# Tail of the decoder step: split processing of the last expert pair, sum of squares of the last rows moved to the Vector engine, and a packed store of those rows

A Trainium2 kernel in raw Bass, reviewed for correctness before it was run.

## The reference

~~~python
import math
import jax, jax.numpy as jnp
from jax import lax
import numpy as np
D_MODEL = 1024
BATCH = 1
SEQ = 256
DEPTH = 2
DEC_BATCH = 8
DEC_SEQ = 4
PAST_LEN = 2048
PAGE_SIZE = 128
CHUNK = 128
A_GROUPS = 8
A_GROUP_DIM = 128
D_A = A_GROUPS * A_GROUP_DIM
D_B = D_MODEL
CONV_W = 31
N_MEM = 256
M_HEADS = 4
M_HEAD_DIM = 256
D_M = M_HEADS * M_HEAD_DIM
PEER_HEADS = 8
PEER_KEY_DIM = 128
PEER_HALF = PEER_KEY_DIM // 2
N_KEYS = 128
N_EXPERTS = N_KEYS * N_KEYS
PEER_TOPK = 16
PEER_BLOCK = 256
EPS = 1e-6
SPLITS = [D_A, 2 * D_A, 2 * D_A + D_B, 2 * D_A + 2 * D_B, 2 * D_A + 2 * D_B + D_M,
          2 * D_A + 2 * D_B + D_M + D_MODEL, 2 * D_A + 2 * D_B + D_M + 2 * D_MODEL]
D_IN = 2 * D_A + 2 * D_B + D_M + 3 * D_MODEL
kernel_name = 'hybrid_sgu_conformer_peer_decoder_step'
def _rmsnorm(x, g):
    xf = x.astype(jnp.float32)
    y = xf * lax.rsqrt(jnp.mean(xf * xf, axis=-1, keepdims=True) + EPS)
    return (y * g.astype(jnp.float32)).astype(x.dtype)
def _layernorm(x, g, b):
    xf = x.astype(jnp.float32)
    mu = jnp.mean(xf, axis=-1, keepdims=True)
    var = jnp.mean(jnp.square(xf - mu), axis=-1, keepdims=True)
    y = (xf - mu) * lax.rsqrt(var + EPS)
    return (y * g.astype(jnp.float32) + b.astype(jnp.float32)).astype(x.dtype)
def _spatial_gate(u, v, ws, bs, ln_g, ln_b):
    n, t, _ = u.shape
    L = min(t, CHUNK)
    nc = t // L
    vn = _layernorm(v, ln_g, ln_b)
    vc = vn.reshape(n, nc, L, A_GROUPS, A_GROUP_DIM)
    w = jnp.tril(ws[:, :L, :L])
    s = jnp.einsum('gts,ncsgd->nctgd', w, vc) + bs[:, :L].T[None, None, :, :, None]
    return u * s.reshape(n, t, D_A), vn
def _causal_depthwise(x_ext, w, b):
    y = lax.conv_general_dilated(x_ext, w[:, None, :], (1,), 'VALID',
                                 dimension_numbers=('NWC', 'WIO', 'NWC'),
                                 feature_group_count=x_ext.shape[-1])
    return y + b
def _mem_attend(q, mk, mv):
    n, t, _ = q.shape
    qh = q.reshape(n, t, M_HEADS, M_HEAD_DIM)
    s = jnp.einsum('nthd,nmhd->nhtm', qh, mk).astype(jnp.float32) * (M_HEAD_DIM ** -0.5)
    p = jax.nn.softmax(s, axis=-1).astype(q.dtype)
    o = jnp.einsum('nhtm,nmhd->nthd', p, mv)
    return o.reshape(n, t, D_M)
def _mixing_sublayer(x, mem_k, mem_v, conv_past, w):
    xn = _rmsnorm(x, w['norm_mix_g'])
    h = xn @ w['w_in']
    u_a, v_a, val_b, gate_b, q_m, gl_a, gl_b, gl_m = jnp.split(h, SPLITS, axis=-1)
    y_a, vn = _spatial_gate(jax.nn.gelu(u_a, approximate=False), jax.nn.gelu(v_a, approximate=False),
                            w['a_ws'], w['a_bs'], w['a_ln_g'], w['a_ln_b'])
    glu = val_b * jax.nn.sigmoid(gate_b)
    ext = jnp.concatenate([conv_past, glu], axis=1)
    new_conv = ext[:, -(CONV_W - 1):]
    c = _causal_depthwise(ext, w['b_conv_w'], w['b_conv_b'])
    y_b = jax.nn.silu(_layernorm(c, w['b_ln_g'], w['b_ln_b']))
    y_m = _mem_attend(q_m, mem_k, mem_v)
    merged = (jax.nn.sigmoid(gl_a) * (y_a @ w['w_o_a'])
              + jax.nn.sigmoid(gl_b) * (y_b @ w['w_o_b'])
              + jax.nn.sigmoid(gl_m) * (y_m @ w['w_o_m']))
    return x + merged @ w['w_out'], vn, new_conv
def _peer(xn, wq, keys, u_tab, v_tab):
    n, t, d = xn.shape
    n_tok = n * t
    n_blk = -(-n_tok // PEER_BLOCK)
    pad = n_blk * PEER_BLOCK - n_tok
    xt = jnp.pad(xn.reshape(n_tok, d), ((0, pad), (0, 0))).reshape(n_blk, PEER_BLOCK, d)
    def block(xb):
        q = (xb @ wq).reshape(PEER_BLOCK, PEER_HEADS, 2, PEER_HALF)
        s = jnp.einsum('bhpk,hpnk->bhpn', q, keys)
        v1, i1 = lax.top_k(s[:, :, 0], PEER_TOPK)
        v2, i2 = lax.top_k(s[:, :, 1], PEER_TOPK)
        cand = (v1[..., :, None] + v2[..., None, :]).reshape(PEER_BLOCK, PEER_HEADS, PEER_TOPK * PEER_TOPK)
        cv, ci = lax.top_k(cand, PEER_TOPK)
        e1 = jnp.take_along_axis(i1, ci // PEER_TOPK, axis=-1)
        e2 = jnp.take_along_axis(i2, ci % PEER_TOPK, axis=-1)
        eid = e1 * N_KEYS + e2
        g = jax.nn.softmax(cv.astype(jnp.float32), axis=-1).astype(xb.dtype)
        hid = jax.nn.gelu(jnp.einsum('bd,bhkd->bhk', xb, u_tab[eid]), approximate=False)
        return jnp.einsum('bhk,bhkd->bd', g * hid, v_tab[eid])
    y = lax.map(block, xt)
    return y.reshape(n_blk * PEER_BLOCK, d)[:n_tok].reshape(n, t, d)
def setup_inputs(seed: int = 0) -> dict:
    key = jax.random.key(seed)
    ks = iter(jax.random.split(key, 40))
    f32 = jnp.float32
    def nrm(shape, scale):
        return jax.random.normal(next(ks), shape, f32) * scale
    def gain(shape):
        return 1.0 + 0.05 * jax.random.normal(next(ks), shape, f32)
    return {
        'x_prompt': nrm((BATCH, SEQ, D_MODEL), 1.0),
        'x_sample': nrm((DEC_BATCH, DEC_SEQ, D_MODEL), 1.0),
        'mem_prompt': nrm((BATCH, N_MEM, D_MODEL), 1.0),
        'cache_mem_k': nrm((DEPTH, DEC_BATCH, N_MEM, M_HEADS, M_HEAD_DIM), 1.0),
        'cache_mem_v': nrm((DEPTH, DEC_BATCH, N_MEM, M_HEADS, M_HEAD_DIM), 1.0),
        'state_conv': nrm((DEPTH, DEC_BATCH, CONV_W - 1, D_B), 0.5),
        'norm_mix_g': gain((DEPTH, D_MODEL)),
        'w_in': nrm((DEPTH, D_MODEL, D_IN), D_MODEL ** -0.5),
        'a_ln_g': gain((DEPTH, D_A)),
        'a_ln_b': nrm((DEPTH, D_A), 0.02),
        'a_ws': nrm((DEPTH, A_GROUPS, CHUNK, CHUNK), 0.5 * CHUNK ** -0.5),
        'a_bs': gain((DEPTH, A_GROUPS, CHUNK)),
        'b_conv_w': nrm((DEPTH, CONV_W, D_B), CONV_W ** -0.5),
        'b_conv_b': nrm((DEPTH, D_B), 0.02),
        'b_ln_g': gain((DEPTH, D_B)),
        'b_ln_b': nrm((DEPTH, D_B), 0.02),
        'mem_norm_g': gain((DEPTH, D_MODEL)),
        'w_mem_k': nrm((DEPTH, D_MODEL, D_M), D_MODEL ** -0.5),
        'w_mem_v': nrm((DEPTH, D_MODEL, D_M), D_MODEL ** -0.5),
        'w_o_a': nrm((DEPTH, D_A, D_MODEL), D_A ** -0.5),
        'w_o_b': nrm((DEPTH, D_B, D_MODEL), D_B ** -0.5),
        'w_o_m': nrm((DEPTH, D_M, D_MODEL), D_M ** -0.5),
        'w_out': nrm((DEPTH, D_MODEL, D_MODEL), 0.5 * D_MODEL ** -0.5),
        'norm_ffn_g': gain((DEPTH, D_MODEL)),
        'peer_wq': nrm((DEPTH, D_MODEL, PEER_HEADS * PEER_KEY_DIM), D_MODEL ** -0.5),
        'peer_keys': nrm((DEPTH, PEER_HEADS, 2, N_KEYS, PEER_HALF), PEER_HALF ** -0.5),
        'peer_u': nrm((DEPTH, N_EXPERTS, D_MODEL), D_MODEL ** -0.5),
        'peer_v': nrm((DEPTH, N_EXPERTS, D_MODEL), (PEER_HEADS * PEER_TOPK) ** -0.5),
        'final_norm_g': gain((D_MODEL,)),
    }
def reference(x_prompt, x_sample, mem_prompt, cache_mem_k, cache_mem_v, state_conv,
              norm_mix_g, w_in, a_ln_g, a_ln_b, a_ws, a_bs, b_conv_w, b_conv_b, b_ln_g, b_ln_b,
              mem_norm_g, w_mem_k, w_mem_v, w_o_a, w_o_b, w_o_m, w_out,
              norm_ffn_g, peer_wq, peer_keys, peer_u, peer_v, final_norm_g):
    xp, xs = x_prompt, x_sample
    n_p, n_mem = mem_prompt.shape[0], mem_prompt.shape[1]
    mk_p, mv_p, conv_p, conv_s, chunk_v_s = [], [], [], [], []
    for l in range(DEPTH):
        lw = {'norm_mix_g': norm_mix_g[l], 'w_in': w_in[l], 'a_ln_g': a_ln_g[l], 'a_ln_b': a_ln_b[l],
              'a_ws': a_ws[l], 'a_bs': a_bs[l], 'b_conv_w': b_conv_w[l], 'b_conv_b': b_conv_b[l],
              'b_ln_g': b_ln_g[l], 'b_ln_b': b_ln_b[l], 'w_o_a': w_o_a[l], 'w_o_b': w_o_b[l],
              'w_o_m': w_o_m[l], 'w_out': w_out[l]}
        mem_n = _rmsnorm(mem_prompt, mem_norm_g[l])
        kp = (mem_n @ w_mem_k[l]).reshape(n_p, n_mem, M_HEADS, M_HEAD_DIM)
        vp = (mem_n @ w_mem_v[l]).reshape(n_p, n_mem, M_HEADS, M_HEAD_DIM)
        zero_past = jnp.zeros((xp.shape[0], CONV_W - 1, D_B), xp.dtype)
        xp, _, cp = _mixing_sublayer(xp, kp, vp, zero_past, lw)
        xp = xp + _peer(_rmsnorm(xp, norm_ffn_g[l]), peer_wq[l], peer_keys[l], peer_u[l], peer_v[l])
        xs, vns, cs = _mixing_sublayer(xs, cache_mem_k[l], cache_mem_v[l], state_conv[l], lw)
        xs = xs + _peer(_rmsnorm(xs, norm_ffn_g[l]), peer_wq[l], peer_keys[l], peer_u[l], peer_v[l])
        mk_p.append(kp)
        mv_p.append(vp)
        conv_p.append(cp)
        conv_s.append(cs)
        chunk_v_s.append(vns)
    y_prompt = _rmsnorm(xp, final_norm_g)
    y_sample = _rmsnorm(xs, final_norm_g)
    new_mem_k_prompt = jnp.stack(mk_p)
    new_mem_v_prompt = jnp.stack(mv_p)
    new_conv_prompt = jnp.stack(conv_p)
    new_conv_sample = jnp.stack(conv_s)
    new_chunk_v_sample = jnp.stack(chunk_v_s)
    return (y_prompt, y_sample, new_mem_k_prompt, new_mem_v_prompt, new_conv_prompt, new_conv_sample, new_chunk_v_sample)
_drawn_inputs = setup_inputs
def setup_inputs(seed=0):
    import zlib
    import numpy as np
    out = dict(_drawn_inputs(seed))
    spreads = {}
    factors = {'a_ln_b': 2.787,
     'a_bs': 4.172,
     'b_conv_b': 4.812,
     'b_ln_g': 3.731,
     'b_ln_b': 8.0,
     'norm_ffn_g': 3.812}
    for name, (base, spread) in spreads.items():
        noise = np.random.default_rng([zlib.crc32(name.encode()), seed]).standard_normal(out[name].shape)
        drawn = base * np.exp(spread * noise) if base else spread * noise
        out[name] = __import__('jax').numpy.asarray(drawn.astype(out[name].dtype))
    for name, factor in factors.items():
        out[name] = (out[name] * factor).astype(out[name].dtype)
    return out
~~~

## The kernel before

This version passed the check below.

Parts that the change does not touch are left out, as marked.

~~~python
from contextlib import ExitStack
import numpy as np
import concourse.bass as bass
from concourse import mybir
F32 = mybir.dt.float32
U32 = mybir.dt.uint32
ALU = mybir.AluOpType
ACT = mybir.ActivationFunctionType
AX = mybir.AxisListType
P = 128
DEPTH = 2
D = 1024
KB = D // P
T_S = 32
NSEQ, DSEQ = 8, 4
TILES = 3
CONV_W = 31
PAST = CONV_W - 1
M = 256
HEADS, HD = 4, 256
EPS = 1e-6
PH, NK, TOPK = 8, 128, 16
NEXP = NK * NK
NEG = -3.0e38
PORTIONS = 2 * DEPTH
COLS = (P, P + T_S)
TB = ((0,), (1, 2))
GROUPS = (4, 5)
STEPS = (8, 10)
FIRST = [sum(STEPS[i % 2] for i in range(m)) for m in range(PORTIONS + 1)]
NSTEP = FIRST[PORTIONS]
PAIRS = 8
SLOTS = 5
SCORE_SLOTS = 10
GROUP = []
# ... lines 36 to 47 left out
EARLY = [(1, "glu", i) for i in range(4)]
KEPT = [("va", 3)]
ITEMS = [it for m in range(PORTIONS) for it in items(m) if it not in EARLY and it[1] != "keys" and it[1:] not in KEPT]
ITEM = {it: n for n, it in enumerate(ITEMS)}
RING = 4
WKIND = [("glu", 8), ("mk", 4), ("mv", 4), ("q", 4), ("va", 4), ("ua", 4), ("mg", 24), ("mw", 24), ("out", 4), ("wq", 4)]
GATE, OWN = (0, 4, 8, 10, 16, 18), (2, 6, 12, 14, 20, 22)
WROW = {}
# ... lines 56 to 58 left out
NW = len(WROW)
PER = dict(
# ... lines 61 to 73 left out
RUN = ("ids", "cmax", "gexp", "scaled", "dots", "gel", "diag", "v_used", "xrep", "xadd")
# ... lines 75 to 118 left out
PLACE = []
# ... lines 120 to 126 left out
LEAD, TAIL = 2, 10
DENSE = ("glu", "mk", "mv", "q", "O", "va", "ua", "sg", "mg", "gt", "pr", "mt", "out")
TURN = []
# ... lines 130 to 139 left out
def reach(m, u):
    last = PAIRS * STEPS[(m - 1) % 2] - TAIL
    place = PLACE[m % 2]
    if u >= last:
# ... lines 144 to 147 left out
def stepper(work):
    head = [next(work, None)]
    def upto(limit):
        while head[0] is not None and head[0] <= limit:
            head[0] = next(work, None)
    return upto
def build(nc, x_in, consts_in, mem_in, cache_in, state_in, w_in, small_in, vecs_in, fing_in, ws_in, wss_in,
          keys_in, uv_in, y_out, memk_out, memv_out, convp_out, convs_out, vn_out):
    with ExitStack() as ctx:
        def sb(name, shape, dt=F32):
            return ctx.enter_context(nc.sbuf_tensor(name, shape, dt))
        def sem(name):
            return ctx.enter_context(nc.semaphore(name))
        S = {name: sem("s_" + name) for name in tuple(PER) + RUN}
        w_landed = [sem(f"w_landed{i}") for i in range(RING)]
        uv_landed = [sem(f"uv_landed{i}") for i in range(SLOTS)]
        x_landed = [sem(f"x_landed{t}") for t in range(TILES)]
        early_landed = [sem(f"early_landed{i}") for i in range(len(EARLY))]
        kept_landed = [sem(f"kept_landed{i}") for i in range(len(KEPT))]
        keys_landed = sem("keys_landed")
        consts_landed, small_landed = sem("consts_landed"), sem("small_landed")
        mem_landed, state_landed, ws_landed = sem("mem_landed"), sem("state_landed"), sem("ws_landed")
        k_stored, v_stored, k_landed, v_landed = sem("k_stored"), sem("v_stored"), sem("k_landed"), sem("v_landed")
        fing_landed, y_rows = sem("fing_landed"), sem("y_rows")
        spread_landed = sem("spread_landed")
        conv_stored, vn_stored, y_stored = sem("conv_stored"), sem("vn_stored"), sem("y_stored")
        sq_y, ms_y, rt_y, one_set = sem("sq_y"), sem("ms_y"), sem("rt_y"), sem("one_set")
        pe_last, u_landed = sem("pe_last"), sem("u_landed")
        uv_region = sb("uv", [P, 2 * SLOTS * 2 * D])
        uvbuf = [uv_region[:, 2 * D * i:2 * D * (i + 1)] for i in range(2 * SLOTS)]
        ring_region = sb("ring", [P, RING * 2 * D])
        ring = [ring_region[:, 2 * D * i:2 * D * (i + 1)] for i in range(RING)]
        kept_region = sb("kept", [P, len(KEPT) * 2 * D])
        kept = [kept_region[:, 2 * D * i:2 * D * (i + 1)] for i in range(len(KEPT))]
        keys_buf = sb("keys", [P, D])
        x = sb("x", [P, TILES, D])
        consts = sb("consts", [P, 2 * P + 32 + 16])
        ident, ones = consts[:, 0:P], consts[:, P:2 * P]
        fold = consts[:, 2 * P:2 * P + 32]
        iota16 = consts[:, 2 * P + 32:2 * P + 48]
        small = sb("small", [P, KB * CONV_W + 5 * KB])
# ... lines 189 to 191 left out
        BS, LN_G, LN_B, FFN_G = (slice(32 * i, 32 * i + KB) for i in range(4))
# ... lines 193 to 204 left out
        rb_mem = merged_flat[:, 0:M]
        ext_p = sb("ext_p", [P, KB, PAST + P])
        ext_s_flat = sb("ext_s", [P, KB * NSEQ * (PAST + DSEQ)])[:, :]
        ext_s = ext_s_flat.rearrange("p (c n t) -> p c n t", c=KB, n=NSEQ)
        memT = ext_s_flat[:, 0:KB * M].rearrange("p (c t) -> p c t", c=KB)
# ... lines 210 to 240 left out
        pick_k = ab_f
        eid_f, gexp, gate, hid, gel = cut(16), cut(16), cut(32), cut(32), cut(32)
        gsum, grec, ncmax = cut(1), cut(1), cut(1)
        diag = sb("diag", [P, 4, 2, 32])
        gated_fold = sb("gated_fold", [P, 2 * PAIRS, 32])
        stat = sb("stat", [P, 60])
        ssq, msq, rt, rstd = (stat[:, 3 * i:3 * i + 3] for i in range(4))
# ... lines 248 to 250 left out
        one, root_one = stat[:, 50:51], stat[:, 51:52]
        x_last, fing_last, y_last, fold_last = (phase[:, 3 * D + 256 * i:3 * D + 256 * (i + 1)] for i in range(4))
        fold_last = fold_last[:, 0:P]
        ssq_last, msq_last, rt_last, rstd_last = (stat[:, 52 + i:53 + i] for i in range(4))
# ... lines 255 to 261 left out
        bank = [ctx.enter_context(nc.psum_tensor(f"bank{i}", [P, 512], F32)) for i in range(8)]
# ... lines 263 to 266 left out
        ROWS = (P, T_S)
# ... lines 268 to 287 left out
        def _(sp):
# ... lines 289 to 319 left out
            for m in range(PORTIONS):
# ... lines 321 to 329 left out
                for n, it in enumerate(items(m)):
# ... lines 331 to 340 left out
                    if p == 1 and n == 8:
                        sp.wait_ge(S["pe_xt"], at("pe_xt", m, 3))
                        sp.wait_ge(S["pe_sc"], at("pe_sc", m, 0))
                        sp.wait_ge(k_stored, 16 * (l + 1))
                        sp.dma_start(phase[:, 0:2 * D], memk_out[rows_l, :]).then_inc(k_landed, 16)
                    load(*it)
                    kind, i = it[1:]
                    if p == 1 and (kind, i) == ("q", 3):
                        sp.wait_ge(S["glu"], at("glu", m, 8))
                        sp.dma_start(convp_out[rows_l, :].rearrange("p (c t) -> p c t", c=KB),
                                     ext_p[:, :, P:P + PAST]).then_inc(conv_stored, 16)
                        sp.dma_start(convs_out[rows_l, :], ext_s_flat).then_inc(conv_stored, 16)
                    if p == 0 and (kind, i) == ("mv", 2):
                        sp.wait_ge(S["kt"], at("kt", m, 4))
                        sp.dma_start(memk_out[rows_l, :], phase[:, 0:2 * D]).then_inc(k_stored, 16)
                    if p == 0 and (kind, i) == ("va", 3):
                        sp.wait_ge(S["vm"], at("vm", m, 4))
                        sp.dma_start(memv_out[rows_l, :], phase[:, 2 * D:4 * D]).then_inc(v_stored, 16)
                    if m == 0 and (kind, i) == ("mv", 0):
                        for to, rows in ((ln_rows[0], LN_G), (ln_rows[1], LN_B), (bs_rows, BS)):
# ... lines 361 to 365 left out
                    if p == 0 and (kind, i) == ("out", 0):
                        sp.wait_ge(S["pe_sgu"], at("pe_sgu", m + 1, 0))
                        sp.dma_start(phase[:, 2 * D:4 * D], memv_out[rows_l, :]).then_inc(v_landed, 16)
                    if (kind, i) == (("mg", 2), ("ck", 5))[p]:
                        sp.wait_ge(S["pe_o"], at("pe_o", m, 4))
# ... lines 371 to 374 left out
                    if p and (kind, i) == ("ua", 1):
                        sp.wait_ge(S["ln_done"], at("ln_done", m, 2))
                        sp.dma_start(vn_out[T_S * l:T_S * (l + 1), :], vn[1]).then_inc(vn_stored, 16)
            sp.wait_ge(S["pe_sc"], at("pe_sc", PORTIONS, 0))
            sp.dma_start(fing, fing_in).then_inc(fing_landed, 16)
            sp.wait_ge(y_rows, 1)
            sp.dma_start(y_out[:, 0:D], y_rows_buf[0]).then_inc(y_stored, 16)
            sp.wait_ge(y_rows, 2)
            sp.dma_start(y_out[0:T_S, 2 * D:3 * D], y_rows_buf[2]).then_inc(y_stored, 16)
            sp.wait_ge(y_rows, 3)
            sp.dma_start(y_out[0:96, D:2 * D], y_rows_buf[1][0:96]).then_inc(y_stored, 16)
            sp.wait_ge(y_rows, 4)
            for q in range(4):
                sp.dma_start(y_out[96:P, D + 256 * q:D + 256 * (q + 1)], y_last[32 * q:32 * (q + 1)]).then_inc(y_stored, 16)
            sp.wait_ge(k_stored, DEPTH * 16)
            sp.wait_ge(v_stored, DEPTH * 16)
            sp.wait_ge(conv_stored, DEPTH * 32)
            sp.wait_ge(vn_stored, DEPTH * 16)
            sp.wait_ge(y_stored, 16 * (TILES + 4))
        @block.gpsimd
        def _(pool):
            def gather(t):
                s, k, b = t // PAIRS, t % PAIRS, t % SLOTS
                pool.wait_ge(S["ids"], s + 1)
                if t == 2:
                    pool.wait_ge(S["pe_xt"], at("pe_xt", 1, 3))
                if t in (3, 4):
                    pool.wait_ge(S["pe_glu"], at("pe_glu", 1, 4 * (t - 2)))
                if t >= SLOTS:
                    pool.wait_ge(S["v_used"], t - SLOTS + 1)
                if t == PAIRS * NSTEP - 1:
                    for half, landed_half in ((0, u_landed), (1, uv_landed[b])):
                        for i in range(2):
                            nc.gpsimd.indirect_dma_start(
                                out=uvbuf[2 * b + i][:, D * half:D * (half + 1)], out_offset=None, in_=uv_in.rearrange("e (h d) -> (e h) d", h=2),
                                in_offset=bass.IndirectOffsetOnAxis(ap=ids_last[:, 2 * half + i:2 * half + i + 1], axis=0),
                            ).then_inc(landed_half, 16)
                    return
                for i in range(2):
                    c = 16 * (s % 2) + 2 * k + i
                    nc.gpsimd.indirect_dma_start(
                        out=uvbuf[2 * b + i], out_offset=None, in_=uv_in,
                        in_offset=bass.IndirectOffsetOnAxis(ap=ids[:, c:c + 1], axis=0),
                    ).then_inc(uv_landed[b], 16)
            def mixing(m):
                l, p = m // 2, m % 2
                place = PLACE[p]
                yield place["tr"]
                if m:
                    pool.wait_ge(S["conv"], at("conv", m, 0))
                if p == 0:
                    if m:
                        pool.wait_ge(conv_stored, 32 * l)
                    nc.gpsimd.memset(ext_p[:, :, 0:PAST], 0.0).then_inc(S["head"], 1)
                else:
                    pool.wait_ge(S["glu"], at("glu", m, 0))
                    nc.gpsimd.tensor_copy(ext_p[:, :, 0:PAST], ext_p[:, :, P:P + PAST]).then_inc(S["head"], 1)
                if p:
                    yield place["va1"]
# ... lines 434 to 448 left out
            first(PLACE[1]["tr"])
            for t in range(SLOTS):
                gather(t)
            for m in range(PORTIONS):
                mix = first if m == 0 else stepper(mixing(m + 1)) if m + 1 < PORTIONS else None
                for u in range(PAIRS * STEPS[m % 2]):
                    t = PAIRS * FIRST[m] + u
                    if t + SLOTS < PAIRS * NSTEP:
                        gather(t + SLOTS)
                    if mix:
                        mix(reach(m + 1, u - 1))
        @block.scalar
        def _(act):
            def A(out, in_, func, name, bias=0.0, scale=1.0, accum=None):
                ins = nc.scalar.activation(out, in_, func, bias=bias, scale=scale, **({} if accum is None else {"accum_out": accum}))
                return ins.then_inc(S[name], 1)
            def norm_rows(m):
                if m >= 2:
                    act.wait_ge(S["pe_sc"], at("pe_sc", m, 0))
                for i, t in enumerate(TB[m % 2]):
                    r = ROWS[i]
                    act.wait_ge(x_landed[t], 16)
                    if m >= 2:
                        act.wait_ge(S["xadd"], sum(GROUPS[j % 2] for j in range(m - 1)))
                    A((xr_first if m == 1 else xr_own)[i], x[0:r, t], ACT.Square, "sq", accum=ssq[0:r, t:t + 1])
                for i, t in enumerate(TB[m % 2]):
                    r = ROWS[i]
                    act.wait_ge(S["ms"], at("ms", m, i + 1))
                    A(rt[0:r, t:t + 1], msq[0:r, t:t + 1], ACT.Sqrt, "rt")
            def mixing(m):
# ... lines 479 to 658 left out
                if p == 0:
# ... lines 660 to 672 left out
                    for i in range(2):
                        yield place[f"mt{i}"]
                        act.wait_ge(S["pe_mt"], at("pe_mt", m, i + 1))
                        A(yMA[:, 4 * i:4 * i + 4, 0:P], dense(m, f"mt{i}")[:, :].rearrange("p (k t) -> p k t", k=4), ACT.Copy, "mt")
                else:
                    yield from gates(0, 8)
# ... lines 679 to 689 left out
                for i, t in enumerate(tiles):
                    r = ROWS[i]
                    act.wait_ge(S["xo"], at("xo", m, 4))
                    A(xnf[i], x[0:r, t], ACT.Square, "sq_f", accum=ssq[0:r, t:t + 1])
                for i, t in enumerate(tiles):
                    r = ROWS[i]
# ... lines 696 to 698 left out
                for i in range(2):
                    act.wait_ge(S["pe_xt2"], at("pe_xt2", m, i + 1))
                    A(xnT[:, 4 * i:4 * i + 4, 0:P], turn[i][:, :].rearrange("p (k t) -> p k t", k=4), ACT.Copy, "xnt2")
                if p:
                    act.wait_ge(S["pe_xt2"], at("pe_xt2", m, 3))
                    A(xnT[:, :, P:P + T_S], turn[2][:, 0:256].rearrange("p (k t) -> p k t", k=8), ACT.Copy, "xnt2")
                def score(k):
                    yield place[f"sc{k}"]
# ... lines 707 to 710 left out
                    for b in range(2):
                        ins = nc.scalar.activation(scores[:, n % SCORE_SLOTS, NK * b:NK * (b + 1)], score_bank(m, k)[b][:, 0:NK], ACT.Copy)
                    ins.then_inc(S["score"], 1)
                for i in range(4):
# ... lines 715 to 718 left out
                    act.wait_ge(S["pe_wq"], at("pe_wq", m, i + 1))
                    A(pqT[:, 2 * i:2 * i + 2, 0:nt], two(turn[i % 3], nt), ACT.Copy, "pq")
                    if m == 0 and i == 0:
                        repeat_rows(0, 2)
# ... lines 723 to 728 left out
            def repeat_rows(gg, i):
                m, t, _, r0 = GROUP[gg]
                if i == 0:
# ... lines 732 to 734 left out
                    if gg >= 2:
                        act.wait_ge(S["dots"], 2 * PAIRS * (gg - 1))
                ins = nc.scalar.activation(xrep[gg % 2][32 * i:32 * (i + 1), :], xnf[1 if t == 2 else 0][r0:r0 + 32], ACT.Copy)
                if i == 3:
                    ins.then_inc(S["xrep"], 1)
            def gate_exp(s):
                act.wait_ge(S["cmax"], s + 1)
                A(gexp, cand_v, ACT.Exp, "gexp", bias=ncmax, accum=gsum)
            def diags(t):
                s, k = t // PAIRS, t % PAIRS
                act.wait_ge(S["gel"], t + 1)
                act.wait_ge(S["scaled"], 2 * s + k // 4 + 1)
                if t >= 4:
                    act.wait_ge(S["v_used"], t - 3)
                for i in range(2):
                    c = 2 * k + i
                    ins = nc.scalar.activation(diag[:, t % 4, i], gated_fold[:, c], ACT.Copy, scale=gel[:, 16 * (s % 2) + c:16 * (s % 2) + c + 1])
                ins.then_inc(S["diag"], 1)
            before = sum(GROUPS[i % 2] for i in range(PORTIONS - 1))
            def final(t, rows, groups):
                act.wait_ge(S["pe_sc"], at("pe_sc", PORTIONS, 0))
                act.wait_ge(S["xadd"], groups)
                nc.scalar.activation(y_rows_buf[t][rows], x[rows, t], ACT.Square, accum_out=ssq[rows, t:t + 1]).then_inc(sq_y, 1)
            def final_root(t, rows, j):
                act.wait_ge(ms_y, j + 1)
                nc.scalar.activation(rt[rows, t:t + 1], msq[rows, t:t + 1], ACT.Sqrt).then_inc(rt_y, 1)
            act.wait_ge(one_set, 1)
            nc.scalar.activation(root_one, one, ACT.Sqrt)
            stepper(mixing(0))(1e9)
            gate_exp(0)
            first = stepper(mixing(1))
            for m in range(PORTIONS):
                mix = first if m == 0 else stepper(mixing(m + 1)) if m + 1 < PORTIONS else None
                for u in range(PAIRS * STEPS[m % 2]):
                    t = PAIRS * FIRST[m] + u
                    s, k = t // PAIRS, t % PAIRS
                    act.wait_ge(S["dots"], t + 1)
                    c = 16 * (s % 2) + 2 * k
                    A(gel[:, c:c + 2], hid[:, c:c + 2], ACT.Gelu, "gel")
                    diags(t)
                    if k == 2 and s + 1 < NSTEP:
                        gate_exp(s + 1)
                    if s % 2 == 0 and k >= 4 and s // 2 + 1 < len(GROUP):
                        repeat_rows(s // 2 + 1, k - 4)
                    if mix:
                        mix(reach(m + 1, u - 1))
                    if m == PORTIONS - 1 and u == 20:
                        final(0, slice(0, P), before)
                        final_root(0, slice(0, P), 0)
                    if m == PORTIONS - 1 and u == 24:
                        final(2, slice(0, T_S), before + 1)
                        final_root(2, slice(0, T_S), 1)
                    if m == PORTIONS - 1 and u == 70:
                        final(1, slice(0, 96), before + 4)
                        final_root(1, slice(0, 96), 2)
            nc.scalar.activation(root_one, one, ACT.Sqrt)
            act.wait_ge(S["xadd"], before + 5)
            nc.scalar.activation(y_last, x_last, ACT.Square, accum_out=ssq_last).then_inc(sq_y, 1)
            act.wait_ge(ms_y, 4)
            nc.scalar.activation(rt_last, msq_last, ACT.Sqrt).then_inc(rt_y, 1)
        @block.vector
        def _(dve):
            V = nc.vector
            def norm_rows(m):
                for i, t in enumerate(TB[m % 2]):
                    r = ROWS[i]
                    dve.wait_ge(S["sq"], at("sq", m, i + 1))
                    V.tensor_scalar(msq[0:r, t:t + 1], ssq[0:r, t:t + 1], 1.0 / D, EPS, ALU.mult, ALU.add).then_inc(S["ms"], 1)
                for i, t in enumerate(TB[m % 2]):
                    r = ROWS[i]
# ... lines 805 to 811 left out
            def mixing(m):
# ... lines 813 to 851 left out
                for c in range(KB):
# ... lines 853 to 863 left out
                    val = dense(m, f"glu{c}")[:, 256:256 + nt]
                    ins = V.tensor_tensor(ext_p[:, c, PAST:], val[:, 0:P], sg[:, c % 2, 0:P], ALU.mult)
                    if p:
                        ins = V.tensor_tensor(ext_s[:, c, :, PAST:], val[:, P:nt].rearrange("p (n t) -> p n t", n=NSEQ),
                                              sg[:, c % 2, P:nt].rearrange("p (n t) -> p n t", n=NSEQ), ALU.mult)
                    ins.then_inc(S["glu"], 1)
# ... lines 870 to 1136 left out
            def top16(vals, idx, src, scratch):
# ... lines 1138 to 1144 left out
                V.max_index(idx[:, 8:16], vals[:, 8:16], scratch)
            def pick_half(s, half):
                if half == 0:
                    m = next(i for i in range(PORTIONS) if s < FIRST[i + 1])
                    dve.wait_ge(S["score"], at("score", m, s - FIRST[m] + 1))
                    dve.drain()
                top16(top_v[:, 16 * half:16 * half + 16], top_i[:, 16 * half:16 * half + 16],
                      scores[:, s % SCORE_SLOTS, NK * half:NK * (half + 1)], rest[:, NK * half:NK * (half + 1)])
            def pick_pairs():
                dve.drain()
# ... lines 1155 to 1161 left out
            def pick_experts(s, l):
# ... lines 1163 to 1170 left out
                dve.drain()
                for half in range(2):
                    part = oh3[:, 16 * half:16 * half + 16]
                    V.tensor_tensor(part, part, top_if[:, 16 * half:16 * half + 16].unsqueeze(1).to_broadcast([P, 16, 16]), ALU.mult)
                dve.drain()
                V.tensor_reduce(pick_k, oh3, AX.X, ALU.add)
                dve.drain()
                V.scalar_tensor_tensor(out=eid_f, in0=pick_k[:, 0:16], scalar=float(NK), in1=pick_k[:, 16:32], op0=ALU.mult, op1=ALU.add)
                dve.drain()
                if s == NSTEP - 1:
                    for half in range(2):
                        V.tensor_scalar(ids_last[:, 2 * half:2 * half + 2], eid_f[:, 14:16], 2.0, float(2 * NEXP * l + half), ALU.mult, ALU.add)
                V.tensor_scalar(ids[:, 16 * (s % 2):16 * (s % 2) + 16], eid_f, float(NEXP * l), None, ALU.add).then_inc(S["ids"], 1)
            def gates(s):
# ... lines 1185 to 1189 left out
            def dots(t):
                s, k, b = t // PAIRS, t % PAIRS, t % SLOTS
                gg = s // 2
                if k == 0 and s % 2 == 0:
                    dve.wait_ge(S["xrep"], gg + 1)
                if t == PAIRS * NSTEP - 1:
                    dve.wait_ge(u_landed, 32)
                else:
                    dve.wait_ge(uv_landed[b], 32 * (t // SLOTS + 1))
                for i in range(2):
                    c = 16 * (s % 2) + 2 * k + i
                    u = uvbuf[2 * b + i][:, 0:D]
                    ins = V.tensor_tensor_reduce(out=u, in0=u, in1=xrep[gg % 2][:, :], scale=1.0, scalar=0.0,
                                                 op0=ALU.mult, op1=ALU.add, accum_out=hid[:, c:c + 1])
                ins.then_inc(S["dots"], 1)
            def scale_fold(s, half):
                c = 16 * (s % 2) + 8 * half
                if s:
                    dve.wait_ge(S["diag"], PAIRS * (s - 1) + 4 * half + 4)
                V.tensor_tensor(gated_fold[:, 8 * half:8 * half + 8], fold.unsqueeze(1).to_broadcast([P, 8, 32]),
                                gate[:, c:c + 8].unsqueeze(2).to_broadcast([P, 8, 32]), ALU.mult).then_inc(S["scaled"], 1)
            def add_group(gg):
                m, t, _, r0 = GROUP[gg]
                dve.wait_ge(S["v_used"], 2 * PAIRS * (gg + 1))
                for i in range(2):
                    if i:
                        dve.drain()
                    for n in range(2):
                        xs = x[r0:r0 + 32, t, 512 * n:512 * (n + 1)]
                        ins = V.tensor_tensor(xs, xs, vbank[gg % 2][32 * (2 * i + n):32 * (2 * i + n + 1), :], ALU.add)
                ins.then_inc(S["xadd"], 1)
            def final(t, rows, j):
                dve.wait_ge(sq_y, j + 1)
                V.tensor_scalar(msq[rows, t:t + 1], ssq[rows, t:t + 1], 1.0 / D, EPS, ALU.mult, ALU.add).then_inc(ms_y, 1)
                dve.wait_ge(rt_y, j + 1)
# ... lines 1225 to 1231 left out
                ins.then_inc(y_rows, 1)
            def last_rows():
                for q in range(4):
                    rows, cols = slice(32 * q, 32 * (q + 1)), slice(256 * q, 256 * (q + 1))
                    V.tensor_copy(x_last[rows], x[96:P, 1, cols])
                    V.tensor_copy(fing_last[rows], fing[rows, cols])
                V.tensor_copy(fold_last.rearrange("p (a b) -> p a b", a=4), fold.unsqueeze(1).to_broadcast([P, 4, 32]))
                dve.drain()
            def last_norm():
                gg = len(GROUP) - 1
                dve.wait_ge(S["v_used"], 2 * PAIRS * (gg + 1))
                V.tensor_tensor(x_last, x_last, vbank[gg % 2][:, 0:256], ALU.add).then_inc(S["xadd"], 1)
                dve.wait_ge(pe_last, 1)
                V.tensor_scalar(msq_last, s_bank[0][:, 0:1], 1.0 / D, EPS, ALU.mult, ALU.add).then_inc(ms_y, 1)
                dve.wait_ge(rt_y, 4)
                V.reciprocal(rstd_last, rt_last)
                dve.drain()
                V.scalar_tensor_tensor(out=y_last, in0=x_last, scalar=rstd_last, in1=fing_last, op0=ALU.mult, op1=ALU.mult).then_inc(y_rows, 1)
            def layer(s):
                return next(i for i in range(PORTIONS) if s < FIRST[i + 1]) // 2
            V.memset(one, 1.0).then_inc(one_set, 1)
            dve.wait_ge(consts_landed, 16)
            stepper(mixing(0))(1e9)
            pick_half(0, 0)
            pick_half(0, 1)
# ... lines 1257 to 1265 left out
            for m in range(PORTIONS):
                mix = first if m == 0 else stepper(mixing(m + 1)) if m + 1 < PORTIONS else None
                for u in range(PAIRS * STEPS[m % 2]):
                    t = PAIRS * FIRST[m] + u
                    s, k = t // PAIRS, t % PAIRS
                    dots(t)
                    if k == 0 and s + 1 < NSTEP:
                        pick_pairs()
                    elif k == 1 and s + 1 < NSTEP:
                        pick_experts(s + 1, layer(s + 1))
                    elif k == 3 and s + 1 < NSTEP:
                        gates(s + 1)
                    elif k == 5 and s + 1 < NSTEP:
                        scale_fold(s + 1, 0)
                    elif k == 6 and s + 2 < NSTEP:
                        pick_half(s + 2, 0)
                    elif k == 7 and s + 2 < NSTEP:
                        pick_half(s + 2, 1)
                    elif mix:
# ... lines 1285 to 1291 left out
                    if m == PORTIONS - 1 and u == 20:
                        final(0, slice(0, P), 0)
                    if m == PORTIONS - 1 and u == 24:
                        final(2, slice(0, T_S), 1)
                    if m == PORTIONS - 1 and u == 70:
                        final(1, slice(0, 96), 2)
                        last_rows()
            last_norm()
        @block.tensor
        def _(pe):
            MM = nc.tensor.matmul
# ... lines 1303 to 1739 left out
                        yield from score(0)
                if m == 0:
                    pe.wait_ge(S["pq"], at("pq", m, 4))
                    transposes(*xr_first, "pe_xt", 1, "xrow")
                for k in range(1, STEPS[p]):
                    yield from score(k)
            def values(t):
                s, k, b = t // PAIRS, t % PAIRS, t % SLOTS
                gg = s // 2
                first, last = s % 2 == 0 and k == 0, s % 2 == 1 and k == PAIRS - 1
                if first and gg >= 2:
                    pe.wait_ge(S["xadd"], gg - 1)
                pe.wait_ge(S["diag"], t + 1)
                pe.wait_ge(uv_landed[b], 32 * (t // SLOTS + 1))
                if gg == len(GROUP) - 1:
                    for i in range(2):
                        for q in range(4):
                            c = D + 256 * q
                            ins = MM(vbank[gg % 2][32 * q:32 * (q + 1), 0:256], diag[:, t % 4, i], uvbuf[2 * b + i][:, c:c + 256],
                                     start=first and i == 0, stop=last and i == 1)
                    ins.then_inc(S["v_used"], 1)
                    return
                for i in range(2):
                    for n in range(2):
                        c = 32 * (2 * i + n)
                        ins = MM(vbank[gg % 2][c:c + 32, :], diag[:, t % 4, i], uvbuf[2 * b + i][:, D + 512 * n:D + 512 * (n + 1)],
                                 start=first, stop=last)
                ins.then_inc(S["v_used"], 1)
            pe.wait_ge(consts_landed, 16)
            stepper(mixing(0))(1e9)
            first = stepper(mixing(1))
            first(PLACE[1]["glu2"])
            for m in range(PORTIONS):
                mix = first if m == 0 else stepper(mixing(m + 1)) if m + 1 < PORTIONS else None
                for u in range(PAIRS * STEPS[m % 2]):
                    values(PAIRS * FIRST[m] + u)
                    if mix:
                        mix(max(reach(m + 1, u), PLACE[1]["glu3"]) if m == 0 else reach(m + 1, u))
            pe.wait_ge(sq_y, 4)
            MM(s_bank[0][:, 0:1], fold_last, ssq_last, start=True, stop=True).then_inc(pe_last, 1)
def kernel(**inputs):
    import concourse.bacc as bacc
    from concourse.bass_utils import run_bass_kernel_spmd
    I = {k: np.asarray(v) for k, v in inputs.items()}
    L = DEPTH
    def cols(w):
        return w.reshape(KB, P, -1).transpose(1, 0, 2)
    xs = I["x_sample"].reshape(T_S, D)
    x_rows = np.stack([I["x_prompt"][0, :P], I["x_prompt"][0, P:], np.concatenate([xs] * 4)], axis=1)
    consts = np.concatenate([np.eye(P), np.ones((P, P)), np.tile(np.eye(32), (4, 1)), np.tile(np.arange(16), (P, 1))], axis=1).astype(np.float32)
    memT = cols(np.ascontiguousarray(I["mem_prompt"][0].T)).reshape(P, -1)
    ck = I["cache_mem_k"].reshape(L, NSEQ, M, HEADS, 2, P).transpose(0, 1, 5, 3, 4, 2).reshape(L, NSEQ, P, -1)
    cv = I["cache_mem_v"].reshape(L, NSEQ, 2, P, D).transpose(0, 1, 3, 2, 4).reshape(L, NSEQ, P, -1)
    cache = np.concatenate([ck, cv], axis=1)
    st = I["state_conv"].reshape(L, NSEQ, PAST, KB, P).transpose(0, 4, 3, 1, 2)
    state = np.concatenate([st, np.zeros(st.shape[:-1] + (DSEQ,), st.dtype)], axis=-1)
    wl = []
    for l in range(L):
# ... lines 1798 to 1808 left out
        for i, (g, name) in enumerate(((part[7], "w_o_m"), (part[5], "w_o_a"), (part[6], "w_o_b"))):
            for first, a in ((GATE, g), (OWN, cols(I[name][l]))):
                for n in range(2):
                    for r in range(2):
                        wide[first[2 * i + n] + r] = a[:, 4 * r:4 * r + 4, 512 * n:512 * (n + 1)].reshape(P, KB, 256)
        tiles += [wide[i] for i in range(24)]
        tiles += quarters(cols(I["w_out"][l])) + quarters(cols(I["peer_wq"][l]))
        wl.append(np.stack(tiles))
    wall = np.stack(wl)
    def chan(a):
        return a.reshape(L, KB, P).transpose(0, 2, 1)
    wc = I["b_conv_w"].reshape(L, CONV_W, KB, P).transpose(0, 3, 2, 1).reshape(L, P, -1)
    small = np.concatenate([wc] + [chan(I[n]) for n in ("norm_mix_g", "mem_norm_g", "b_conv_b", "b_ln_g", "b_ln_b")], axis=2)
    vecs = np.stack([I["a_bs"], *(I[n].reshape(L, KB, P) for n in ("a_ln_g", "a_ln_b", "norm_ffn_g"))], axis=1)
    vecs = np.concatenate([vecs, np.zeros((L, 4, 32 - KB, P), vecs.dtype)], axis=2)
    fing = np.broadcast_to(I["final_norm_g"][None], (P, D))
    ws = I["a_ws"].transpose(0, 3, 1, 2)
    wss = np.zeros((L, NSEQ, DSEQ, KB, NSEQ, DSEQ), ws.dtype)
    for n in range(NSEQ):
        wss[:, n, :, :, n, :] = ws[:, :DSEQ, :, :DSEQ]
    keys = I["peer_keys"].transpose(0, 2, 4, 1, 3)
    arrays = {
        "x_in": x_rows.reshape(P, TILES, D), "consts_in": consts, "mem_in": memT, "cache_in": cache.reshape(-1, 2 * D),
        "state_in": state.reshape(L * P, -1), "w_in": wall.reshape(L * NW * P, -1), "small_in": small.reshape(L * P, -1),
        "vecs_in": vecs.reshape(L * P, P), "fing_in": fing, "ws_in": ws.reshape(L * P, -1),
        "wss_in": wss.reshape(L * T_S, -1), "keys_in": keys.reshape(L * P, -1),
        "uv_in": np.concatenate([I["peer_u"], I["peer_v"]], axis=2).reshape(-1, 2 * D),
    }
    arrays = {k: np.ascontiguousarray(a) for k, a in arrays.items()}
    outs = {
        "y_out": (P, 3 * D), "memk_out": (L * P, 2 * D), "memv_out": (L * P, 2 * D), "convp_out": (L * P, KB * PAST),
        "convs_out": (L * P, KB * NSEQ * (PAST + DSEQ)), "vn_out": (L * T_S, D),
    }
    nc = bacc.Bacc("TRN2", target_bir_lowering=False, num_devices=1, dynamic_dma_scratch_size=4096)
    args = {k: nc.dram_tensor(k, a.shape, mybir.dt.from_np(a.dtype), kind="ExternalInput").ap() for k, a in arrays.items()}
    args.update({k: nc.dram_tensor(k, s, F32, kind="ExternalOutput").ap() for k, s in outs.items()})
    build(nc, **args)
    r = run_bass_kernel_spmd(nc, [arrays], core_ids=[0]).results[0]
    y = r["y_out"].reshape(P, TILES, D)
    y_prompt = np.concatenate([y[:, 0], y[:, 1]])[None]
    y_sample = y[:T_S, 2].reshape(NSEQ, DSEQ, D)
    mk = r["memk_out"].reshape(L, P, KB, M).transpose(0, 3, 2, 1).reshape(L, 1, M, HEADS, HD)
    mvv = r["memv_out"].reshape(L, P, 2, D).transpose(0, 2, 1, 3).reshape(L, 1, M, HEADS, HD)
    cp = r["convp_out"].reshape(L, P, KB, PAST).transpose(0, 3, 2, 1).reshape(L, 1, PAST, D)
    cs = r["convs_out"].reshape(L, P, KB, NSEQ, PAST + DSEQ)[..., DSEQ:].transpose(0, 3, 4, 2, 1).reshape(L, NSEQ, PAST, D)
    vn = r["vn_out"].reshape(L, NSEQ, DSEQ, D)
    return tuple(np.ascontiguousarray(a) for a in (y_prompt, y_sample, mk, mvv, cp, cs, vn))
~~~

## The change

The change shortens the serial chain at the end of the kernel. The last expert pair is handled one expert at a time: each Gelu, diagonal and value matmul starts as soon as its own operand is ready, under four new semaphores. The sum of squares of the last 32 prompt rows is computed by the Vector engine directly after the residual add, without a hand-off to the Scalar engine. Those rows leave in one 128-partition store to extra columns of `y_out`, and the host puts them back in place.

~~~diff
--- before.py
+++ after.py
@@ -172,8 +172,9 @@
         spread_landed = sem("spread_landed")
         conv_stored, vn_stored, y_stored = sem("conv_stored"), sem("vn_stored"), sem("y_stored")
         sq_y, ms_y, rt_y, one_set = sem("sq_y"), sem("ms_y"), sem("rt_y"), sem("one_set")
         pe_last, u_landed = sem("pe_last"), sem("u_landed")
+        first_dot, first_gel, first_diag, first_landed = sem("first_dot"), sem("first_gel"), sem("first_diag"), sem("first_landed")
         uv_region = sb("uv", [P, 2 * SLOTS * 2 * D])
         uvbuf = [uv_region[:, 2 * D * i:2 * D * (i + 1)] for i in range(2 * SLOTS)]
         ring_region = sb("ring", [P, RING * 2 * D])
         ring = [ring_region[:, 2 * D * i:2 * D * (i + 1)] for i in range(RING)]
@@ -383,15 +384,14 @@
             sp.dma_start(y_out[0:T_S, 2 * D:3 * D], y_rows_buf[2]).then_inc(y_stored, 16)
             sp.wait_ge(y_rows, 3)
             sp.dma_start(y_out[0:96, D:2 * D], y_rows_buf[1][0:96]).then_inc(y_stored, 16)
             sp.wait_ge(y_rows, 4)
-            for q in range(4):
-                sp.dma_start(y_out[96:P, D + 256 * q:D + 256 * (q + 1)], y_last[32 * q:32 * (q + 1)]).then_inc(y_stored, 16)
+            sp.dma_start(y_out[:, TILES * D:TILES * D + 256], y_last).then_inc(y_stored, 16)
             sp.wait_ge(k_stored, DEPTH * 16)
             sp.wait_ge(v_stored, DEPTH * 16)
             sp.wait_ge(conv_stored, DEPTH * 32)
             sp.wait_ge(vn_stored, DEPTH * 16)
-            sp.wait_ge(y_stored, 16 * (TILES + 4))
+            sp.wait_ge(y_stored, 16 * (TILES + 1))
         @block.gpsimd
         def _(pool):
             def gather(t):
                 s, k, b = t // PAIRS, t % PAIRS, t % SLOTS
@@ -402,14 +402,14 @@
                     pool.wait_ge(S["pe_glu"], at("pe_glu", 1, 4 * (t - 2)))
                 if t >= SLOTS:
                     pool.wait_ge(S["v_used"], t - SLOTS + 1)
                 if t == PAIRS * NSTEP - 1:
-                    for half, landed_half in ((0, u_landed), (1, uv_landed[b])):
+                    for half in range(2):
                         for i in range(2):
                             nc.gpsimd.indirect_dma_start(
                                 out=uvbuf[2 * b + i][:, D * half:D * (half + 1)], out_offset=None, in_=uv_in.rearrange("e (h d) -> (e h) d", h=2),
                                 in_offset=bass.IndirectOffsetOnAxis(ap=ids_last[:, 2 * half + i:2 * half + i + 1], axis=0),
-                            ).then_inc(landed_half, 16)
+                            ).then_inc(u_landed if half == 0 else (first_landed, uv_landed[b])[i], 16)
                     return
                 for i in range(2):
                     c = 16 * (s % 2) + 2 * k + i
                     nc.gpsimd.indirect_dma_start(
@@ -749,8 +749,19 @@
                 for i in range(2):
                     c = 2 * k + i
                     ins = nc.scalar.activation(diag[:, t % 4, i], gated_fold[:, c], ACT.Copy, scale=gel[:, 16 * (s % 2) + c:16 * (s % 2) + c + 1])
                 ins.then_inc(S["diag"], 1)
+            def last_pair(t):
+                s, k = t // PAIRS, t % PAIRS
+                act.wait_ge(S["scaled"], 2 * s + k // 4 + 1)
+                act.wait_ge(S["v_used"], t - 3)
+                for i in range(2):
+                    c = 2 * k + i
+                    g = gel[:, 16 * (s % 2) + c:16 * (s % 2) + c + 1]
+                    act.wait_ge((first_dot, S["dots"])[i], (1, t + 1)[i])
+                    nc.scalar.activation(g, hid[:, 16 * (s % 2) + c:16 * (s % 2) + c + 1], ACT.Gelu).then_inc((first_gel, S["gel"])[i], 1)
+                    act.wait_ge((first_gel, S["gel"])[i], (1, t + 1)[i])
+                    nc.scalar.activation(diag[:, t % 4, i], gated_fold[:, c], ACT.Copy, scale=g).then_inc((first_diag, S["diag"])[i], 1)
             before = sum(GROUPS[i % 2] for i in range(PORTIONS - 1))
             def final(t, rows, groups):
                 act.wait_ge(S["pe_sc"], at("pe_sc", PORTIONS, 0))
                 act.wait_ge(S["xadd"], groups)
@@ -767,8 +778,11 @@
                 mix = first if m == 0 else stepper(mixing(m + 1)) if m + 1 < PORTIONS else None
                 for u in range(PAIRS * STEPS[m % 2]):
                     t = PAIRS * FIRST[m] + u
                     s, k = t // PAIRS, t % PAIRS
+                    if t == PAIRS * NSTEP - 1:
+                        last_pair(t)
+                        break
                     act.wait_ge(S["dots"], t + 1)
                     c = 16 * (s % 2) + 2 * k
                     A(gel[:, c:c + 2], hid[:, c:c + 2], ACT.Gelu, "gel")
                     diags(t)
@@ -787,10 +801,8 @@
                     if m == PORTIONS - 1 and u == 70:
                         final(1, slice(0, 96), before + 4)
                         final_root(1, slice(0, 96), 2)
             nc.scalar.activation(root_one, one, ACT.Sqrt)
-            act.wait_ge(S["xadd"], before + 5)
-            nc.scalar.activation(y_last, x_last, ACT.Square, accum_out=ssq_last).then_inc(sq_y, 1)
             act.wait_ge(ms_y, 4)
             nc.scalar.activation(rt_last, msq_last, ACT.Sqrt).then_inc(rt_y, 1)
         @block.vector
         def _(dve):
@@ -1200,8 +1212,10 @@
                     c = 16 * (s % 2) + 2 * k + i
                     u = uvbuf[2 * b + i][:, 0:D]
                     ins = V.tensor_tensor_reduce(out=u, in0=u, in1=xrep[gg % 2][:, :], scale=1.0, scalar=0.0,
                                                  op0=ALU.mult, op1=ALU.add, accum_out=hid[:, c:c + 1])
+                    if t == PAIRS * NSTEP - 1 and i == 0:
+                        ins.then_inc(first_dot, 1)
                 ins.then_inc(S["dots"], 1)
             def scale_fold(s, half):
                 c = 16 * (s % 2) + 8 * half
                 if s:
@@ -1240,8 +1254,11 @@
             def last_norm():
                 gg = len(GROUP) - 1
                 dve.wait_ge(S["v_used"], 2 * PAIRS * (gg + 1))
                 V.tensor_tensor(x_last, x_last, vbank[gg % 2][:, 0:256], ALU.add).then_inc(S["xadd"], 1)
+                dve.drain()
+                V.tensor_tensor_reduce(out=y_last, in0=x_last, in1=x_last, scale=1.0, scalar=0.0,
+                                       op0=ALU.mult, op1=ALU.add, accum_out=ssq_last).then_inc(sq_y, 1)
                 dve.wait_ge(pe_last, 1)
                 V.tensor_scalar(msq_last, s_bank[0][:, 0:1], 1.0 / D, EPS, ALU.mult, ALU.add).then_inc(ms_y, 1)
                 dve.wait_ge(rt_y, 4)
                 V.reciprocal(rstd_last, rt_last)
@@ -1748,12 +1765,17 @@
                 gg = s // 2
                 first, last = s % 2 == 0 and k == 0, s % 2 == 1 and k == PAIRS - 1
                 if first and gg >= 2:
                     pe.wait_ge(S["xadd"], gg - 1)
-                pe.wait_ge(S["diag"], t + 1)
-                pe.wait_ge(uv_landed[b], 32 * (t // SLOTS + 1))
+                final = t == PAIRS * NSTEP - 1
+                if not final:
+                    pe.wait_ge(S["diag"], t + 1)
+                    pe.wait_ge(uv_landed[b], 32 * (t // SLOTS + 1))
                 if gg == len(GROUP) - 1:
                     for i in range(2):
+                        if final:
+                            pe.wait_ge((first_diag, S["diag"])[i], (1, t + 1)[i])
+                            pe.wait_ge((first_landed, uv_landed[b])[i], (16, 32 * (t // SLOTS) + 16)[i])
                         for q in range(4):
                             c = D + 256 * q
                             ins = MM(vbank[gg % 2][32 * q:32 * (q + 1), 0:256], diag[:, t % 4, i], uvbuf[2 * b + i][:, c:c + 256],
                                      start=first and i == 0, stop=last and i == 1)
@@ -1835,17 +1857,18 @@
         "uv_in": np.concatenate([I["peer_u"], I["peer_v"]], axis=2).reshape(-1, 2 * D),
     }
     arrays = {k: np.ascontiguousarray(a) for k, a in arrays.items()}
     outs = {
-        "y_out": (P, 3 * D), "memk_out": (L * P, 2 * D), "memv_out": (L * P, 2 * D), "convp_out": (L * P, KB * PAST),
+        "y_out": (P, 3 * D + 256), "memk_out": (L * P, 2 * D), "memv_out": (L * P, 2 * D), "convp_out": (L * P, KB * PAST),
         "convs_out": (L * P, KB * NSEQ * (PAST + DSEQ)), "vn_out": (L * T_S, D),
     }
     nc = bacc.Bacc("TRN2", target_bir_lowering=False, num_devices=1, dynamic_dma_scratch_size=4096)
     args = {k: nc.dram_tensor(k, a.shape, mybir.dt.from_np(a.dtype), kind="ExternalInput").ap() for k, a in arrays.items()}
     args.update({k: nc.dram_tensor(k, s, F32, kind="ExternalOutput").ap() for k, s in outs.items()})
     build(nc, **args)
     r = run_bass_kernel_spmd(nc, [arrays], core_ids=[0]).results[0]
-    y = r["y_out"].reshape(P, TILES, D)
+    y = r["y_out"][:, 0:TILES * D].reshape(P, TILES, D).copy()
+    y[96:P, 1] = r["y_out"][:, TILES * D:].reshape(4, 32, 256).transpose(1, 0, 2).reshape(32, D)
     y_prompt = np.concatenate([y[:, 0], y[:, 1]])[None]
     y_sample = y[:T_S, 2].reshape(NSEQ, DSEQ, D)
     mk = r["memk_out"].reshape(L, P, KB, M).transpose(0, 3, 2, 1).reshape(L, 1, M, HEADS, HD)
     mvv = r["memv_out"].reshape(L, P, 2, D).transpose(0, 2, 1, 3).reshape(L, 1, M, HEADS, HD)
~~~

## The check

The check is the build for the chip, then a run in the instruction-level simulator with its race detector on. The run must end, and the outputs must be finite and agree with the reference within bounds. The ways it can end:

A. it passes
B. a data race: two accesses to the same memory (SBUF, PSUM or DRAM) that nothing orders, a PSUM bank conflict among them
C. a semaphore race: a wait that different increments can meet, or an increment or clear that is not ordered with a wait and can change what the wait sees
D. deadlock or hang: instructions wait on each other for ever, whether the build finds the cycle, the simulator stops, or the run times out
E. NaN or inf turns up in an output or on the way
F. wrong values: finite, but they differ from the reference by more than the check allows
G. a read of memory that was never written or still holds another tile's data, or an access out of bounds
H. the build refuses the kernel: no space, an operand or instruction that the hardware rules do not allow, or a check of the builder such as low-precision accumulation
I. the chip stops the program with an error

## The review, before the run

Constants: `NSTEP` = 36, so the last pair is t = 287, with s = 35, k = 7, b = 2, `t // SLOTS` = 57 and `t % 4` = 3. `GROUP` has 18 entries, so gg = 17 and `values(287)` takes the `len(GROUP) - 1` branch that holds the new waits.

**Gather semaphores.** The two U halves add 32 to `u_landed`, and `dots` waits for 32. V half 0 adds 16 to `first_landed`, and PE waits for 16. V half 1 adds 16 to `uv_landed[2]`. That semaphore had 57 earlier uses (t = 2, 7, …, 282), which is 1824. PE waits for `32 * (t // SLOTS) + 16` = 1840, exactly the final total. PE and DVE both passed 1824 at t = 282, and the gather is issued only after `v_used` reaches 283, so no other increment can meet the wait. Nothing still waits for the old 1856.

**Dot to Gelu to diag.** `first_dot` sits on the i = 0 reduce and `S["dots"]` on i = 1, reaching 288. ACT waits for each before reading its `hid` column, 30 then 31. It waits for `first_gel` or `S["gel"]` (288) before using `g` as `scale`, so the same-engine read-after-write is covered. `diag[:, 3, i]` was last read by `values(283)`, and `v_used >= t - 3` = 284 covers that. `gated_fold` is covered by `scaled >= 72`, as before.

**Break on ACT.** At u = 79 the skipped work is empty: `s + 1 < NSTEP` is false, s is odd, `mix` is None, and u is not 20, 24 or 70. It is also the last portion.

**PE.** For every other t the two waits stay as they were. For t = 287 each i waits for its own diag and V half. `start` stays false, `stop` falls on i = 1, and `v_used` reaches 288, which `last_norm` awaits.

**Sum of squares.** The add writes `x_last`, `dve.drain()` follows, then `tensor_tensor_reduce` reads it and writes `y_last` and `ssq_last`. This has the same form as `dots`. Both inputs start on partition 0, all are fp32, and `x_last` and `y_last` occupy different 256-column pieces of `phase`. The later write of `y_last` comes after `pe_last`, which follows the reduce.

**Earlier users of the `y_last` columns.** ACT used to make this write; now DVE does. DVE has waited for `v_used` 288, which follows PE's wait on the last diag. Everything ACT did or knew up to that point is therefore ordered before it.

**`sq_y` with two producers.** This deserves the least trust. ACT makes increments 1 to 3 in `final`, and DVE makes the fourth. DVE's own `dve.wait_ge(sq_y, j + 1)` with j = 2 stands at u = 70, before `last_norm` in program order. The fourth increment therefore cannot overtake the first three, and PE's wait for 4 has one meaning. `fold_last` and `ssq_last` are both DVE writes ordered before that increment.

**Rest of the tail.** `ms_y` gets 3 + 1 and ACT waits for 4; `rt_y` gets 3 + 1 and DVE waits for 4. The final `xadd` increment is no longer awaited, which is harmless because its reader is now DVE. PE writes `s_bank[0]` only after the DVE read of `vbank`, and the two are different banks, so no bank overlap appears. The waits form a chain DVE, ACT, PE, DVE, PE, DVE, ACT, DVE, SP without a cycle.

**Store.** `y_out` is now 3D + 256 wide, and the store is [128, 256] on both sides. There are four stores in all, 64 against `16 * (TILES + 1)` = 64. On the host, partition 32q + r holds row 96 + r, columns 256q onward. `reshape(4, 32, 256).transpose(1, 0, 2)` restores that, and it overwrites the rows of `y[96:P, 1]` that the device no longer writes. The other unwritten part, the sample rows above 32, was unwritten before and is discarded.

**Build.** Four more semaphores are needed. The visible lists leave the total open, since `PER` is not shown. The Trainium skill's overview page gives 256 hardware semaphores per core.

**Numerics.** A 256-element fp32 sum per partition followed by the same fold changes only rounding.

Chances: A 0.91, B 0.03, C 0.025, D 0.01, E 0.003, F 0.01, G 0.004, H 0.007, I 0.001.

Forecast: A

## The result

The version passed the check. It also gave the right result on a Trainium2 chip.

## Which parts matter

Each of these was run through the same check:

- the change without its part at lines 1752 to 1847 (from `pe.wait_ge(S["diag"], t + 1)`) of the kernel before: was refused by the build ("IndexError: slice (Some(3072), Some(3328), None) for dimension 1 is out of range [0, 3072] for [128, 3072] /   line 1862, in kernel: build(nc, **args) /   line 288, in build: @block.sync")

## Why

The numbers come from `NSTEP` = 8 + 10 + 8 + 10 = 36. The last pair is t = 287, with s = 35, k = 7, b = 2, `t // SLOTS` = 57 and `t % 4` = 3.

**V halves.** Slot 2 has 57 earlier uses, t = 2 to 282 in steps of five, so `uv_landed[2]` stands at 1824. The final gather adds only 16 to it, because `(first_landed, uv_landed[b])[i]` sends the other 16 elsewhere. PE waits for 16 on `first_landed` and for `32 * (t // SLOTS) + 16` = 1840, the exact total. Each wait can be met only by its own transfer.

Two slips were close. With both halves left on `uv_landed[b]`, a wait for 1840 could be met by a mixture of the two transfers. With the old threshold of 1856 and the new gather, PE would wait for ever. Neither was run.

**Dot, Gelu, diagonal, matmul.** `first_dot` is attached to the i = 0 reduce, and `S["dots"]` reaches 288 only on i = 1. ACT waits for the one that matches each column, then for its own Gelu before using `g` as `scale`. PE waits for `first_diag`, then for `S["diag"]` at 288. The slice `diag[:, 3, i]` was last read by `values(283)`, and `act.wait_ge(S["v_used"], t - 3)` asks for 284, which covers it. Without the wait between the Gelu and the Copy, ACT could read a stale `g`; that was not run.

**`sq_y` with two producers.** ACT makes the first three increments and DVE now makes the fourth. At u = 70, `final(1, slice(0, 96), 2)` makes DVE execute `dve.wait_ge(sq_y, j + 1)` with j = 2. That comes before `last_norm` in DVE's program, so the count is 3 before DVE adds to it, and PE's wait for 4 has one meaning. Without that wait the order would also have followed from a longer chain: ACT's third increment precedes its last diagonal in its in-order queue, PE waits for that diagonal, and DVE waits for `v_used` at 288.

**Last rows on DVE.** The add into `x_last` is followed by `dve.drain()` and then by the reduce, so the same-engine read is ordered. The reduce uses `y_last` as its product output. The later real write of `y_last` stands behind `dve.wait_ge(pe_last, 1)`, which PE raises only after `sq_y` reaches 4. At the end ACT no longer waits for the last `xadd` increment. It needs only `ms_y` at 4, which DVE raises after that chain.

**Store.** `y_out` has 3D + 256 columns, and the single store fills columns 3072 to 3327 on all 128 partitions. Four stores add 64 to `y_stored`, which matches `16 * (TILES + 1)`. On the host, `reshape(4, 32, 256).transpose(1, 0, 2)` puts partition 32q + r back at row 96 + r, columns from 256q.

The run with the part at lines 1752 to 1847 left out was refused with an index error on a dimension of 3072. It shows that the new store needs the wider `y_out`. It says nothing about the PE waits in the same part, because the build stopped first.

The pass itself shows that the simulator's race detector found no conflict and the values agree. It does not separate one ordering from another. No run removes a single semaphore, and no timing is shown, so whether the tail became shorter is not settled.

## On a chip

This version also gave the right result on a Trainium2 chip, so the simulator pass is backed by at least one real run. How many runs were made, and under what DMA timing, is not shown. For other timings the argument rests on the code's waits for full counts, which the Trainium skill's page "DMA: Bandwidth & Descriptors" names as the only proof that a transfer has landed.

## The review in hindsight

The forecast was right. One useful step was the review's treatment of `sq_y`, which it marked as the place deserving the least trust. It found `dve.wait_ge(sq_y, j + 1)` with j = 2 at u = 70, ahead of `last_norm` in DVE's program, and so closed the one semaphore that gained a second producer.

The count for the V halves was equally useful. It set 57 earlier uses, 1824, against the new total of 1840, and checked that no wait for 1856 remained.

The review also paired the new width of `y_out` with the store. The run with that part left out confirms that pairing, since the build refused the store into 3072 columns.

Two points were left partly open and said so or rest on hidden lines: the total number of semaphores, because `PER` is not shown, and the earlier users of the `y_last` columns. The second was closed by a sound ordering argument: DVE's wait for `v_used` at 288 follows PE's wait on ACT's last diag. No real flaw shows in the review.

## What to carry to other kernels

When a wait is split so that two transfers in flight together can be consumed one at a time, give each its own semaphore and recompute every threshold from the number of earlier uses; partial counts on a semaphore that both raise do not say which transfer landed. When an increment moves to another engine, look for a wait in that engine's own program that orders it after the other producer's increments. When a store is repacked, check the tensor's width, the final completion count and the host's unpacking together.
